# A change to a kernel

A Trainium2 kernel in raw Bass. Each change is traced through the code before it is run; then its result is given, and at the end why.

## The inputs

From the reference program:

~~~python
D_MODEL = 1024
BATCH = 1
SEQ = 512
DEPTH = 2
EXPAND = 2
D_INNER = EXPAND * D_MODEL
HEAD_DIM = 64
ROPE_THETA = 500000.0
ROPE_DIM = HEAD_DIM // 4
BLOCK = 128
EPS = 1e-6
DA_WIDTH = D_INNER // 2
DA_VDIM = 2 * HEAD_DIM
DA_HEADS = DA_WIDTH // DA_VDIM
HG_WIDTH = D_INNER - DA_WIDTH
HG_EXPAND = 128
HG_HEADS = HG_WIDTH // HG_EXPAND
HG_CHUNK = 64
SW_HEADS = D_INNER // HEAD_DIM
SW_KV_HEADS = SW_HEADS // 8
SW_WINDOW = 128
N_EVEN = (DEPTH + 1) // 2
N_ODD = DEPTH // 2
EVEN_SIZES = (DA_WIDTH, DA_WIDTH, DA_WIDTH, DA_WIDTH,
              HG_WIDTH, HG_WIDTH, HG_WIDTH, HG_WIDTH, HG_WIDTH)
ODD_SIZES = (D_INNER, SW_KV_HEADS * HEAD_DIM, SW_KV_HEADS * HEAD_DIM, D_INNER)
EVEN_IN = sum(EVEN_SIZES)
ODD_IN = sum(ODD_SIZES)
kernel_name = "hybrid_diffattn_hgrn2_swa_encoder"
_drawn_inputs = setup_inputs
def setup_inputs(seed: int = 0) -> dict:
    key = jax.random.key(seed)
    ks = jax.random.split(key, 16)
    f32 = jnp.float32
    nrm = lambda k, shp, sc: jax.random.normal(k, shp, f32) * sc
    return {
        "x": nrm(ks[0], (BATCH, SEQ, D_MODEL), 1.0),
        "norm_even": 1.0 + nrm(ks[1], (N_EVEN, D_MODEL), 0.02),
        "w_in_even": nrm(ks[2], (N_EVEN, D_MODEL, EVEN_IN), D_MODEL ** -0.5),
        "lambda_qk": nrm(ks[3], (N_EVEN, 4, HEAD_DIM), 0.1),
        "subln_w": 1.0 + nrm(ks[4], (N_EVEN, DA_VDIM), 0.02),
        "hgrn_norm_w": 1.0 + nrm(ks[5], (N_EVEN, HG_EXPAND), 0.02),
        "hgrn_lb_logits": nrm(ks[6], (2, N_EVEN, HG_WIDTH), 0.5),
        "w_out_even": nrm(ks[7], (N_EVEN, D_INNER, D_MODEL), D_INNER ** -0.5),
        "norm_odd": 1.0 + nrm(ks[8], (N_ODD, D_MODEL), 0.02),
        "w_in_odd": nrm(ks[9], (N_ODD, D_MODEL, ODD_IN), D_MODEL ** -0.5),
        "sink_logits": nrm(ks[10], (N_ODD, SW_HEADS), 0.5),
        "w_out_odd": nrm(ks[11], (N_ODD, D_INNER, D_MODEL), D_INNER ** -0.5),
        "final_norm": 1.0 + nrm(ks[12], (D_MODEL,), 0.02),
    }
def setup_inputs(seed=0):
    import zlib
    import numpy as np
    out = dict(_drawn_inputs(seed))
    spreads = {}
    factors = {'norm_even': 3.165,
     'lambda_qk': 8.0,
     'subln_w': 8.0,
     'hgrn_norm_w': 6.455,
     'norm_odd': 8.0,
     'sink_logits': 8.0,
     'final_norm': 2.893}
    for name, (base, spread) in spreads.items():
        noise = np.random.default_rng([zlib.crc32(name.encode()), seed]).standard_normal(out[name].shape)
        drawn = base * np.exp(spread * noise) if base else spread * noise
        out[name] = __import__('jax').numpy.asarray(drawn.astype(out[name].dtype))
    for name, factor in factors.items():
        out[name] = (out[name] * factor).astype(out[name].dtype)
    return out
~~~

## The kernel

This version passes the check below. Parts that the changes do not touch are left out, as marked.

~~~python
from contextlib import ExitStack
import numpy as np
import concourse.bass as bass
from concourse import mybir
ALU = mybir.AluOpType
ACT = mybir.ActivationFunctionType
AX_X = mybir.AxisListType.X
F32 = mybir.dt.float32
F32R = mybir.dt.float32r
BF16 = mybir.dt.bfloat16
U8 = mybir.dt.uint8
P = 128
SEQ = 512
DM = 1024
KT = DM // P
DI = 2 * DM
HD = 64
ROPE = HD // 4
NC = SEQ // P
HEADS = 8
PAIRS = 16
# ... lines 22 to 25 left out
SCALE = HD ** -0.5
LAM_INIT = 0.8 - 0.6 * 1.0
EPS = 1e-6
MASKED = -1e30
EXP_LOG = "natural_log_exp_and_others"
DMA = 16
SWAP = list(range(ROPE // 2, ROPE)) + list(range(ROPE // 2)) + list(range(ROPE, 32))
class Count:
    def __init__(self, sem, per=0, lead=0, unit=1):
        self.sem, self.per, self.lead, self.unit = sem, per, lead, unit
    def at(self, h, n):
        return self.unit * (self.lead + self.per * h + n)
    def due(self, h, n):
        return not isinstance(self.at(h, n), int) or self.at(h, n) > 0
# ... lines 40 to 47 stand in the diff
        return self.t[at]
def split_product(pe, out, hi, lo, moving_hi, moving_lo, start, stop):
    pe.matmul(out, hi, moving_hi, start=start, stop=False)
# ... lines 51 to 78 stand in the diff
    def __init__(self, nc, ctx, name, xT, w, scaled, rstd, hH, hL):
        sem = lambda s: Count(ctx.enter_context(nc.semaphore(f"{name}_{s}")))
        self.scaled_to, self.high, self.low = map(sem, ("scaled", "high", "low"))
        self.xT, self.w, self.scaled, self.rstd, self.hH, self.hL = xT, w, scaled, rstd, hH, hL
    def highs(self, act):
        for k in range(KT):
            act.wait_ge(self.scaled_to.sem, self.scaled_to.at(0, k + 1))
            act.activation(self.hH[:, k], self.scaled[:, k % 2], ACT.Copy).then_inc(self.high.sem, 1)
    def scale(self, dve):
        for k in range(KT + 1):
            if k < KT:
                if k >= 2:
                    dve.wait_ge(self.high.sem, self.high.at(0, k - 1))
                    dve.wait_ge(self.low.sem, self.low.at(0, k - 1))
                dve.scalar_tensor_tensor(out=self.scaled[:, k % 2], in0=self.xT[:, k], scalar=self.w[:, k:k + 1],
                                         in1=self.rstd, op0=ALU.mult, op1=ALU.mult).then_inc(self.scaled_to.sem, 1)
            if k >= 1:
                dve.wait_ge(self.high.sem, self.high.at(0, k))
                dve.tensor_tensor(self.hL[:, k - 1], self.scaled[:, (k - 1) % 2], self.hH[:, k - 1].bitcast(F32),
                                  ALU.subtract).then_inc(self.low.sem, 1)
    def project(self, pe, parts, banks):
        for k in range(KT):
            pe.wait_ge(self.low.sem, self.low.at(0, k + 1))
            for (w_hi, w_lo), bank in zip(parts, banks):
                mm = split_product(pe, bank[:], w_hi[:, k], w_lo[:, k], self.hH[:, k], self.hL[:, k],
# ... lines 104 to 115 stand in the diff
        parts = sb("parts", [P, 2, SEQ], F32R)
# ... lines 117 to 123 left out
        vt = sb("vt", [P, SEQ])
# ... lines 125 to 132 left out
        soft = sb("soft", [P, 2, SEQ])
        decay = sb("decay", [P, 2, SEQ])
        scaled = sb("scaled", [P, 2, 2, SEQ])
        attT = sb("attT", [P, 2560])
# ... lines 137 to 143 left out
        att = attT[:, 0:NC * SEQ].rearrange("p (s t) -> p s t", s=NC)
        att_diag = attT[:, :].rearrange("p (c w) -> p c w", w=SEQ + P)[:, :, 0:P]
# ... lines 146 to 152 stand in the diff
        x_landed = [sem(f"x_landed{i}", unit=DMA) for i in range(2)]
        landed = sem("constants_landed", unit=DMA)
# ... lines 155 to 157 left out
        ready = sem("constants_ready")
        lam_steps = sem("lambda_steps")
        w_in_sem = [sem(f"weights{i}_landed", 3, 1, unit=DMA) for i in range(3)]
        w_high, w_low = sem("weights_high", 9, 3), sem("weights_low", 9, 3)
# ... lines 162 to 165 left out
        summed = sem("decays_summed", 2 * NC)
# ... lines 167 to 171 left out
        squared = sem("squared", 2, -1)
        rooted = sem("rooted", 2, -1)
# ... lines 174 to 179 left out
        place_go = sem("place_go")
# ... lines 181 to 187 stand in the diff
        def bank_of(n):
            return PB[(n - 1) % 3], (n - 1) // 3 + 1
        def near(ap, l, first=0):
# ... lines 191 to 202 left out
        def final(h, first=HEADS - 1):
# ... lines 204 to 206 left out
        def out_bank(h, j):
            if final(h, HEADS):
                return (O, o_use(h, j // 2 + 2)) if j % 2 == 0 else (W, j // 2 + 1)
            if final(h) and j >= 4:
                return {4: (W, 3), 5: (PB[1], 3), 6: (W, 4), 7: (PB[2], 3)}[j]
# ... lines 212 to 218 stand in the diff
            sp.dma_start(eye[:], eye_d).then_inc(x_landed[0].sem, DMA)
            for i in range(2):
                for a in range(2):
                    part = x[2 * a * P:2 * (a + 1) * P, i * SEQ:(i + 1) * SEQ].rearrange("(t p) d -> p t d", p=P)
                    sp.dma_start(x_tiles[a][:, :, i * SEQ:(i + 1) * SEQ], part).then_inc(x_landed[i].sem, DMA)
# ... lines 224 to 227 left out
            def load(h, n):
                if w_low.due(h, n - 3):
                    sp.wait_ge(w_low.sem, w_low.at(h, n - 3))
                sp.sem_inc(load_go.sem, 1)
                head = h + 1 if n > 6 else h
                col = SECTION[(n - 1) % 9 + 1] * DM + head * P
                s = (n + 2) % 3
                sp.dma_start(w_raw[s][:], w_cols[:, :, bass.ds(col, P)]).then_inc(w_in_sem[s].sem, DMA)
# ... lines 236 to 242 stand in the diff
                sp.sem_inc(load_go.sem, 1)
                row = m * DM + h * P
                sp.dma_start(o_raw[:], w_out[bass.ds(row, P), :]).then_inc(o_in.sem, DMA)
# ... lines 246 to 253 left out
            def move_k(h):
                sp.wait_ge(roped.sem, roped.at(h, 10))
                for c in range(2):
                    for twice in range(2):
                        sp.dma_start(ks[HD * twice:HD * twice + HD, c, :, :].bitcast(F32),
                                     parts[HD * c:HD * c + HD, :, :].bitcast(F32)).then_inc(k_moved.sem, DMA)
# ... lines 260 to 265 left out
            def iteration(h, last):
# ... lines 267 to 276 left out
                if not last:
                    load(h, 12)
                    move_q(h)
                    move_k(h)
            iteration(0, False)
# ... lines 282 to 287 stand in the diff
            pe.sem_inc(W.full.sem, 1)
            for k in range(KT):
# ... lines 290 to 293 left out
                for t in range(NC):
                    mm = pe.transpose(S[k % 2][:, t * P:(t + 1) * P], x_tiles[t // 2][:, t % 2, k * P:(k + 1) * P],
# ... lines 296 to 302 stand in the diff
                    pe.wait_ge(w_low.sem, w_low.at(h, n))
# ... lines 304 to 456 left out
# ... lines 457 to 463 stand in the diff
            for k in range(0, KT, 2):
                act.wait_ge(x_turned.sem, x_turned.at(0, k + 1))
                act.activation(xT[:, k], S[0][:], ACT.Copy).then_inc(x_kept[0].sem, 1)
# ... lines 467 to 472 left out
            def high(h, n):
                s = (n + 2) % 3
                act.wait_ge(w_in_sem[s].sem, w_in_sem[s].at(h, (n + 2) // 3))
                bank, use = bank_of(n - 3)
                if bank.full.due(h, use):
                    act.wait_ge(bank.full.sem, bank.full.at(h, use))
                act.activation(w_hi[s][:], w_raw[s][:], ACT.Copy).then_inc(w_high.sem, 1)
# ... lines 480 to 503 left out
            def root(h, use, n):
                act.wait_ge(T.full.sem, T.full.at(h, use))
                if (y_da if n == 1 else y_hg).due(h, 0 if n == 1 else 1):
                    act.wait_ge((y_da if n == 1 else y_hg).sem, (y_da if n == 1 else y_hg).at(h, 0 if n == 1 else 1))
                act.activation(rstd[:], T[:], ACT.Ln, bias=eps, scale=1.0 / P).then_inc(T.free.sem, 1)
                act.wait_ge(T.free.sem, T.free.at(h, use))
                act.activation(rstd[:], rstd[:], ACT.Exp, scale=-0.5).then_inc(rooted.sem, 1)
# ... lines 511 to 521 left out
            def keep_values(h, use, into, out_use):
                act.wait_ge(T.full.sem, T.full.at(h, use))
                if O.full.due(h, out_use):
                    act.wait_ge(O.full.sem, O.full.at(h, out_use))
                act.activation(into[:, :, :].rearrange("p c f -> p (c f)"), T[:], ACT.Copy).then_inc(T.free.sem, 1)
# ... lines 527 to 531 left out
            def silu(h, n, into):
                bank, use = bank_of(n)
                act.wait_ge(bank.full.sem, bank.full.at(h, use))
                act.activation(into[:], bank[:], ACT.Silu).then_inc(bank.free.sem, 1)
# ... lines 536 to 579 left out
            def keep_vt(h, n, turned_use):
# ... lines 581 to 584 left out
                act.activation(vt[:], bank[:], ACT.Copy).then_inc(bank.free.sem, 1)
# ... lines 586 to 592 stand in the diff
            act.activation(lam_e, lam_e, ACT.Exp).then_inc(lam_steps.sem, 1)
            high(0, 1)
# ... lines 595 to 598 left out
            def iteration(h, first, last):
# ... lines 600 to 627 left out
                silu(h, 6, gate_a)
                act.preload_act_table_set(EXP_LOG)
# ... lines 630 to 636 stand in the diff
# ... lines 637 to 661 left out
            root(HEADS, 0, 1)
# ... lines 663 to 670 stand in the diff
            dve.sem_inc(W.free.sem, 1)
            for at, value in ((ones, 1.0), (eps, EPS), (gf[:, :, 0:1], 0.0), (gb[:, :, 0:1], 0.0)):
                dve.memset(at, value).then_inc(ready.sem, 1)
# ... lines 674 to 856 left out
            def low(h, n):
                s = (n + 2) % 3
                dve.wait_ge(w_high.sem, w_high.at(h, n))
                dve.tensor_tensor(w_lo[s][:], w_raw[s][:], w_hi[s][:].bitcast(F32),
                                  ALU.subtract).then_inc(w_low.sem, 1)
# ... lines 862 to 879 left out
            def iteration(h, first, last):
# ... lines 881 to 910 left out
# ... lines 911 to 917 stand in the diff
# ... lines 918 to 951 left out
# ... lines 952 to 966 stand in the diff
        o_hi, o_lo = sb("o_hi2", [P, 2, DM], F32R), sb("o_lo2", [P, 2, DM], F32R)
        y = sb("y2", [P, 2, 2, SEQ], F32R)
        parts = sb("parts2", [P, 2, SEQ], F32R)
# ... lines 970 to 974 left out
        summed = sb("summed", [P, SEQ])
        spread = sb("spread", [P, 2 * NC, HD])
        gate = sb("gate2", [P, 2, SEQ])
        gated = sb("gated", [P, 2, SEQ])
        vt = sb("vt2", [P, SEQ])
        turned = sb("turned2", [P, 2, SEQ])
        soft = sb("soft2", [P, 2, SEQ])
        small = sb("small2", [P, 64])
        sink, neg_sink = sb("sink", [P, 2 * PAIRS]), sb("neg_sink", [P, 2 * PAIRS])
        row_squares, row_rstd = sb("row_squares", [P, NC, 2]), sb("row_rstd", [P, NC])
        band_raw = sb("band_raw", [P, 2, P])
        band, eye_b = sb("band", [P, 2, P], BF16), sb("eye_b", [P, P], BF16)
        w_final = soft[:, :, :].rearrange("p a t -> p (a t)")
        rows = [w[:, :, :].rearrange("p k c -> p (k c)") for w in w_raw]
# ... lines 989 to 1012 stand in the diff
# ... lines 1013 to 1015 left out
        row_turned, row_squared, row_rooted = ([sem(f"pair{p}_rows_{what}") for p in range(2)]
# ... lines 1017 to 1023 stand in the diff
                 (1, 0): ((PB[0], 4), (T[0], 9)), (1, 1): ((T[1], 9), (PB[1], 3))}
        TWO = {(0, 0): (O, 4), (0, 2): (S[0], 9), (0, 4): (S[1], 9), (0, 6): (W, 11),
               (1, 0): (PB[0], 4), (1, 2): (T[0], 9), (1, 4): (T[1], 9), (1, 6): (PB[1], 3)}
# ... lines 1027 to 1033 stand in the diff
            lo, hi = max(0, t - 1), min(NC - 1, t + 1)
# ... lines 1035 to 1037 left out
        def turn_of(half, steady):
            return 5 * half + 1 if steady else 10
# ... lines 1040 to 1057 stand in the diff
                    sp.wait_ge(o_low.sem, o_low.at(h, m - 1))
                sp.sem_inc(load_go.sem, 1)
                row = m * DM + h * P
                sp.dma_start(o_raw[:, m], w_out[bass.ds(row, P), :]).then_inc(o_in[m].sem, DMA)
            def load_last(m):
                s, n = m, 3 + m
                sp.wait_ge(w_low.sem, w_low.at(HEADS - 1, n - SLOTS))
                row = m * DM + (HEADS - 1) * P
                sp.dma_start(w_raw[s][:, :, :].rearrange("p k c -> p (k c)"),
                             w_out[row:row + P, :]).then_inc(w_in_sem[s].sem, DMA)
            def move_q(h, half, roped_to):
                sp.wait_ge(roped.sem, roped.at(h, roped_to))
                for c in range(2):
                    for i in range(2):
                        sp.dma_start(qs[HD * i:HD * i + HD, half, c, :].bitcast(F32),
                                     parts[HD * c:HD * c + HD, i, :].bitcast(F32)).then_inc(q_moved.sem, DMA)
            def move_k(g, roped_to):
                sp.wait_ge(roped.sem, roped.at(0, roped_to))
                for c in range(2):
                    to = ks[:, (2 * g + c) * 2 * SEQ:(2 * g + c + 1) * 2 * SEQ].rearrange("p (i t) -> p i t", i=2)
# ... lines 1078 to 1088 stand in the diff
# ... lines 1089 to 1105 left out
            iteration(0, True, False)
# ... lines 1107 to 1114 stand in the diff
                    sp.wait_ge(kept.sem, kept.at(0, 2 * t + i + 1))
                    sp.dma_start(out[t * P:(t + 1) * P, i * SEQ:(i + 1) * SEQ],
                                 rows[t][:, i * SEQ:(i + 1) * SEQ]).then_inc(stores.sem, DMA)
            sp.wait_ge(stores.sem, stores.at(0, 2 * NC))
        @block.tensor
        def _(pe):
            def proj(h, n, first=0, end=KT):
                bank, use = bank_of(n)
                if first == 0:
                    if w_low.due(h, n):
# ... lines 1125 to 1131 stand in the diff
                if end == KT:
# ... lines 1133 to 1189 left out
            def turn_values(g):
                pe.wait_ge(PB[1].free.sem, PB[1].free.at(0, g - 2))
                if v_kept.due(0, g):
                    pe.wait_ge(v_kept.sem, v_kept.at(0, g))
# ... lines 1194 to 1200 stand in the diff
            proj(0, -1)
            turn_values(1)
            proj(0, 0)
            pe.wait_ge(ready.sem, ready.at(0, 3))
            pe.wait_ge(v_kept.sem, v_kept.at(0, 2))
            pe.wait_ge(k_moved.sem, k_moved.at(0, 8))
            def half_step(h, half, group, group_before, zeroth, last):
                n = 1 if half == 0 else 3
                before, h_before = 1 - half, (h if half else h - 1)
# ... lines 1210 to 1265 left out
                    mm.then_inc(bank.full.sem, 1)
            def add_first_part(j, bank):
                pe.wait_ge(y_low.sem, y_low.at(HEADS - 1, 1))
                pe.wait_ge(w_low.sem, w_low.at(HEADS - 1, 3))
                split_product(pe, bank[:], w_hi[0][:, j], w_lo[0][:, j], parts[:, 0], parts[:, 1],
                              False, True).then_inc(bank.full.sem, 1)
            def two_tiles(p, j):
                h, (bank, use) = HEADS - 1, TWO[p, j]
                pe.wait_ge(pair_low.sem, pair_low.at(0, p + 1))
                pe.wait_ge(w_low.sem, w_low.at(h, 4))
                pe.wait_ge(bank.free.sem, bank.free.at(h, use - 1))
                for i in range(2):
                    to = bank[:, pair(i)]
                    if j < 6:
                        split_product(pe, to, w_hi[0][:, j + i], w_lo[0][:, j + i], parts[:, 0, pair(p)],
                                      parts[:, 1, pair(p)], True, False)
                    mm = split_product(pe, to, w_hi[1][:, j + i], w_lo[1][:, j + i], y[:, 1, 0, pair(p)],
                                       y[:, 1, 1, pair(p)], j >= 6, True)
                mm.then_inc(bank.full.sem, 1)
            def last_values(t):
                lo, n = window(t)
                if t == 2:
                    pe.wait_ge(PB[1].free.sem, PB[1].free.at(HEADS - 1, 1))
# ... lines 1289 to 1359 left out
        @block.scalar
# ... lines 1361 to 1370 stand in the diff
                act.wait_ge(o_in[m].sem, o_in[m].at(h, 1))
                act.wait_ge(W.full.sem, W.full.at(h, 10))
                act.activation(o_hi[:, m], o_raw[:, m], ACT.Copy).then_inc(o_high.sem, 1)
            def soft_max(h, half, t):
                _, n = window(t)
# ... lines 1376 to 1397 left out
            def high_y(h, half):
                act.wait_ge(scaled_y.sem, scaled_y.at(h, half + 1))
                act.wait_ge(W.full.sem, W.full.at(h, 10))
                act.activation(y[:, half, 0], gated[:, half], ACT.Copy).then_inc(y_high.sem, 1)
            def exp_sink(h, half):
# ... lines 1403 to 1434 stand in the diff
                if not first:
                    high_turn(h_before, before, 3)
# ... lines 1437 to 1440 left out
                if half:
                    high(h, 4)
                    high(h, 5)
                soft_max(h, half, 0)
# ... lines 1445 to 1451 stand in the diff
                if not half:
                    high(h, 3)
# ... lines 1454 to 1532 left out
# ... lines 1533 to 1544 stand in the diff
# ... lines 1545 to 1547 left out
                dve.tensor_tensor(turned[:, 0], bank[:], rope[:, 0], ALU.mult).then_inc(roped.sem, 1)
# ... lines 1549 to 1579 left out
            def keep_values(g):
                dve.wait_ge(v_high.sem, v_high.at(0, g + 1))
                dve.tensor_tensor(v[:, :, 2 * g:2 * g + 2, 1], T[0][:].rearrange("p (c e f) -> p c e f", e=2, f=HD),
                                  v[:, :, 2 * g:2 * g + 2, 0].bitcast(F32), ALU.subtract).then_inc(v_kept.sem, 1)
# ... lines 1584 to 1616 left out
            def add_out(h, js, use):
                for j in js:
                    dve.wait_ge(W.full.sem, W.full.at(h, use))
                    dve.wait_ge(W.free.sem, W.free.at(h, use - 1))
# ... lines 1621 to 1627 stand in the diff
            def low_out(h, m):
# ... lines 1629 to 1644 stand in the diff
                out = lambda j: zeroth or add_out(h, [4 * half + j], 5 * half + 2 + j)
                if not first:
# ... lines 1647 to 1670 left out
# ... lines 1671 to 1676 stand in the diff
# ... lines 1677 to 1679 left out
                if last:
                    low(h, 4)
                elif not half:
# ... lines 1683 to 1688 stand in the diff
# ... lines 1689 to 1804 left out
def hybrid_encoder(nc, x, norm_even, w_in_even, lambda_qk, subln_w, hgrn_norm_w, w_out_even, norm_odd, w_in_odd,
                   sink_logits, w_out_odd, final_norm, rope_d, levels_d, eye_d, band_d, out):
    with ExitStack() as ctx:
        sb = lambda name, shape, dt=F32: ctx.enter_context(nc.sbuf_tensor(name, shape, dt))
        xT = sb("xT", [P, KT, SEQ])
        eye, ones, eps = sb("eye", [P, P]), sb("ones", [P, P]), sb("eps", [P, 1])
        rope = sb("rope", [P, 2, SEQ])
# ... lines 1812 to 1823 stand in the diff
    ang = np.arange(SEQ, dtype=f32)[None, :] * inv[:, None].astype(f32)
    cos, sin = np.cos(ang).astype(f32), np.sin(ang).astype(f32)
    rope = np.zeros((P, 2, SEQ), f32)
# ... lines 1827 to 1836 left out
    band = np.stack([np.where(k >= q, 0.0, MASKED), np.where(k <= q, 0.0, MASKED)], 1).astype(f32)
# ... lines 1838 to 1862 left out
~~~

## The check

Each version is built for the chip and then run in the instruction-level simulator with its race detector on. The run must end, and the outputs must be finite and agree with the reference within bounds. A version can fail by a data race, a semaphore race, a deadlock, NaN or inf, wrong values, a read of memory that it has not written, or a refusal by the build. The simulator fills memory that was never written with NaN and refuses most reads of bytes that still belong to an earlier tile. The race detector takes semaphore waits and drains, with what follows from them, as order. Queue order serves between TensorE's matmuls and transposes, except in the row-tile case below; on another engine it does not order a compute instruction's write after an earlier compute instruction's read, whatever the distance. It also counts as data races, when nothing orders them, two engines on one PSUM bank and 32-partition quadrant, reads included; two matmuls from different row tiles of one tiling mode into one bank and quadrant; and two Pool instructions in which different Q7 cores both read or both write the same 16 partitions, the cores being counted from each operand's start partition. A wait on an engine's compute instruction covers its earlier compute instructions. Most reads of SBUF or PSUM bytes last written under another tensor's name are refused, padding included.

## Change 1, to the kernel above

~~~diff
--- before.py
+++ after.py
@@ -40,8 +40,8 @@
 def chunked(ap, width=P):
     return ap.rearrange("p (c w) -> p c w", w=width)
 class Bank:
-    def __init__(self, nc, ctx, name, per=0, lead=0):
-        self.t = ctx.enter_context(nc.psum_tensor(f"bank_{name}", [P, SEQ], F32))
+    def __init__(self, nc, ctx, name, per=0, lead=0, tensor=None):
+        self.t = ctx.enter_context(nc.psum_tensor(f"bank_{name}", [P, SEQ], F32)) if tensor is None else tensor
         self.full = Count(ctx.enter_context(nc.semaphore(f"{name}_full")), per, lead)
         self.free = Count(ctx.enter_context(nc.semaphore(f"{name}_free")), per, lead)
     def __getitem__(self, at):
@@ -51,28 +51,30 @@
     pe.matmul(out, hi, moving_lo, start=False, stop=False)
     return pe.matmul(out, lo, moving_hi, start=False, stop=stop)
 class Root:
-    def __init__(self, nc, ctx, name, xT, ones, eps, squares, rstd, bank):
+    def __init__(self, nc, ctx, name, xT, ones, eps, squares, rstd):
         sem = lambda s: Count(ctx.enter_context(nc.semaphore(f"{name}_{s}")))
         self.squared, self.added, self.summed = map(sem, ("squared", "added", "summed"))
         self.logged, self.rooted = map(sem, ("logged", "rooted"))
-        self.xT, self.ones, self.eps, self.squares, self.rstd, self.bank = xT, ones, eps, squares, rstd, bank
+        self.xT, self.ones, self.eps, self.squares, self.rstd = xT, ones, eps, squares, rstd
     def square(self, act, k):
-        if k >= 4:
-            act.wait_ge(self.added.sem, self.added.at(0, max(1, k - 4)))
-        act.activation(self.squares[k % 4], self.xT[:, k], ACT.Square).then_inc(self.squared.sem, 1)
+        slots = len(self.squares)
+        if k >= slots:
+            act.wait_ge(self.added.sem, self.added.at(0, max(1, k - slots)))
+        act.activation(self.squares[k % slots], self.xT[:, k], ACT.Square).then_inc(self.squared.sem, 1)
     def add(self, dve, k):
         dve.wait_ge(self.squared.sem, self.squared.at(0, k + 1))
         if k == 1:
             dve.tensor_tensor(self.rstd, self.squares[0], self.squares[1], ALU.add).then_inc(self.added.sem, 1)
         else:
             dve.wait_ge(self.added.sem, self.added.at(0, k - 1))
-            dve.tensor_tensor(self.rstd, self.rstd, self.squares[k % 4], ALU.add).then_inc(self.added.sem, 1)
-    def sum(self, pe):
+            dve.tensor_tensor(self.rstd, self.rstd, self.squares[k % len(self.squares)],
+                              ALU.add).then_inc(self.added.sem, 1)
+    def sum(self, pe, bank):
         pe.wait_ge(self.added.sem, self.added.at(0, KT - 1))
-        pe.matmul(self.bank[:], self.ones, self.rstd, start=True, stop=True).then_inc(self.summed.sem, 1)
-    def root(self, act):
+        pe.matmul(bank[:], self.ones, self.rstd, start=True, stop=True).then_inc(self.summed.sem, 1)
+    def root(self, act, bank):
         act.wait_ge(self.summed.sem, self.summed.at(0, 1))
-        act.activation(self.rstd, self.bank[:], ACT.Ln, bias=self.eps, scale=1.0 / DM).then_inc(self.logged.sem, 1)
+        act.activation(self.rstd, bank[:], ACT.Ln, bias=self.eps, scale=1.0 / DM).then_inc(self.logged.sem, 1)
         act.wait_ge(self.logged.sem, self.logged.at(0, 1))
         act.activation(self.rstd, self.rstd, ACT.Exp, scale=-0.5).then_inc(self.rooted.sem, 1)
 class Scale:
@@ -104,12 +106,41 @@
                                    k == 0, k == KT - 1)
                 if k == KT - 1:
                     mm.then_inc(bank.full.sem, 1)
+class Unscaled:
+    def __init__(self, nc, ctx, name, xT, w, hH, hL):
+        sem = lambda s: Count(ctx.enter_context(nc.semaphore(f"{name}_{s}")))
+        self.high, self.low = map(sem, ("high", "low"))
+        self.xT, self.w, self.hH, self.hL = xT, w, hH, hL
+    def split_high(self, act, k):
+        act.activation(self.hH[:, k], self.xT[:, k], ACT.Copy, scale=self.w[:, k:k + 1]).then_inc(self.high.sem, 1)
+    def split_low(self, dve, k):
+        dve.wait_ge(self.high.sem, self.high.at(0, k + 1))
+        dve.scalar_tensor_tensor(out=self.hL[:, k], in0=self.xT[:, k], scalar=self.w[:, k:k + 1],
+                                 in1=self.hH[:, k].bitcast(F32), op0=ALU.mult,
+                                 op1=ALU.subtract).then_inc(self.low.sem, 1)
+class Handover:
+    def __init__(self, nc, ctx, xT, wn, ones, eps, rstd):
+        self.hH = ctx.enter_context(nc.sbuf_tensor("hH", [P, KT, SEQ], F32R))
+        self.hL = ctx.enter_context(nc.sbuf_tensor("hL", [P, KT, SEQ], F32R))
+        tensors = [ctx.enter_context(nc.psum_tensor(f"bank_proj{b}", [P, SEQ], F32)) for b in range(2)]
+        self.tensors = tensors
+        self.PB = [Bank(nc, ctx, f"odd_proj{b}", 2, 2 + b, tensors[b]) for b in range(2)]
+        self.raw = Unscaled(nc, ctx, "unscaled", xT, wn[:, 1], self.hH, self.hL)
+        self.rms = Root(nc, ctx, "rms_next", xT, ones, eps, None, rstd)
+        self.w_landed = [Count(ctx.enter_context(nc.semaphore(f"odd_weights{i}_landed")), 1,
+                               (1, 1, 2, 1)[i], DMA) for i in range(4)]
+    def project(self, pe, w_hi, w_lo, bank, tiles):
+        for k in tiles:
+            pe.wait_ge(self.raw.low.sem, self.raw.low.at(0, k + 1))
+            mm = split_product(pe, bank[:], w_hi[:, k], w_lo[:, k], self.hH[:, k], self.hL[:, k], k == 0, k == KT - 1)
+            if k == KT - 1:
+                mm.then_inc(bank.full.sem, 1)
 def even_layer(nc, w_raw, w_hi, w_lo, wn, rstd, xT, eye, ones, rope, eps, x, w_in, w_out, norm, lam, subln, hgw,
-               rope_d, levels_d, eye_d, w_in_next, norm_next):
+               rope_d, levels_d, eye_d, w_in_next, norm_next, over):
     with ExitStack() as ctx:
         sb = lambda name, shape, dt=F32: ctx.enter_context(nc.sbuf_tensor(name, shape, dt))
         sem = lambda name, *a, **k: Count(ctx.enter_context(nc.semaphore(name)), *a, **k)
-        hH, hL = sb("hH", [P, KT, SEQ], F32R), sb("hL", [P, KT, SEQ], F32R)
+        hH, hL = over.hH, over.hL
         o_raw = sb("o_raw", [P, DM])
         o_hi, o_lo = sb("o_hi", [P, 2, DM], F32R), sb("o_lo", [P, 2, DM], F32R)
         y = sb("y", [P, 2, 2, SEQ], F32R)
@@ -146,7 +177,7 @@
         key_sum = attT[:, NC * SEQ:2560]
         mask_raw = scaled[:, :, :, :].rearrange("p a b t -> p (a b t)")[:, 0:LEVELS * P].rearrange(
             "p (l t) -> p l t", t=P)
-        PB = [Bank(nc, ctx, f"proj{b}", 3, 1) for b in range(3)]
+        PB = [Bank(nc, ctx, f"proj{b}", 3, 1, (*over.tensors, None)[b]) for b in range(3)]
         S = [Bank(nc, ctx, "score0", 10, 0), Bank(nc, ctx, "score1", 9, 0)]
         O, W = Bank(nc, ctx, "out", 6, -4), Bank(nc, ctx, "wide", 4, -3)
         T = Bank(nc, ctx, "turn", 8, 0)
@@ -181,7 +212,8 @@
         load_go = sem("load_go")
         near_exp, near_scaled = sem("near_decays", LEVELS), sem("near_scaled", LEVELS)
         squares = (turned[:, 0], turned[:, 1], decay[:, 0], decay[:, 1])
-        rms, rms_next = (Root(nc, ctx, name, xT, ones, eps, squares, rstd[:], T) for name in ("rms", "rms_next"))
+        rms, rms_next = Root(nc, ctx, "rms", xT, ones, eps, squares, rstd[:]), over.rms
+        rms_next.squares = [chunked(attT[:, 0:4 * SEQ], SEQ)[:, i] for i in range(4)] + list(squares)
         nrm = Scale(nc, ctx, "norm_even", xT, wn[:, 0], soft, rstd[:], hH, hL)
         w_cols, w_next = (w.rearrange("(k p) n -> p k n", p=P) for w in (w_in, w_in_next))
         SECTION = {1: 5, 2: 6, 3: 7, 4: 4, 5: 8, 6: 3, 7: 0, 8: 1, 9: 2}
@@ -212,7 +244,7 @@
             return (W, j // 2 + 1) if j % 2 == 0 else (O, j // 2 + 2)
         last_hi = ks[:, :, :, :].rearrange("p c i t -> p (c i t)").rearrange("p (m d) -> p m d", m=2)
         last_lo = [tile[:, :, :].rearrange("p i t -> p (i t)") for tile in (qs, parts)]
-        last_y = hH[:, 0:2]
+        last_y = w_hi[2][:, :, :].rearrange("p k c -> p (k c)").rearrange("p (i t) -> p i t", i=2)
         block = ctx.enter_context(nc.Block())
         @block.sync
         def _(sp):
@@ -236,7 +268,12 @@
             def load_next(n):
                 sp.wait_ge(w_low.sem, w_low.at(HEADS - 1, n - 3))
                 s, col = n - 7, ODD_FIRST[n - 7]
-                sp.dma_start(w_raw[s][:], w_next[:, :, col:col + P]).then_inc(w_in_sem[s].sem, DMA)
+                count = over.w_landed[s] if n == 9 else w_in_sem[s]
+                sp.dma_start(w_raw[s][:], w_next[:, :, col:col + P]).then_inc(count.sem, DMA)
+            def load_odd(i):
+                sp.wait_ge(w_low.sem, w_low.at(HEADS - 1, 7 + i))
+                col = (DI + 3 * P, 0)[i]
+                sp.dma_start(w_raw[i][:], w_next[:, :, col:col + P]).then_inc(over.w_landed[i].sem, DMA)
             def load_out(h, m):
                 if o_low.due(h, m):
                     sp.wait_ge(o_low.sem, o_low.at(h, m))
@@ -282,6 +319,8 @@
             with sp.Fori(1, HEADS - 1) as h:
                 iteration(h, False)
             iteration(HEADS - 1, True)
+            for i in range(2):
+                load_odd(i)
         @block.tensor
         def _(pe):
             pe.sem_inc(O.full.sem, 1)
@@ -296,7 +335,7 @@
                                       eye[:])
                 mm.then_inc(x_turned.sem, 1)
             pe.wait_ge(ready.sem, ready.at(0, 4))
-            rms.sum(pe)
+            rms.sum(pe, T)
             def proj(h, n, first=0, end=KT):
                 bank, use = bank_of(n)
                 if first == 0:
@@ -457,7 +496,8 @@
             sum_squares(HEADS, 0, 1)
             out_tiles(HEADS - 1, [6, 7])
             out_tiles(HEADS, range(8))
-            rms_next.sum(pe)
+            over.project(pe, w_hi[0], w_lo[0], over.PB[0], range(KT))
+            over.project(pe, w_hi[1], w_lo[1], over.PB[1], range(2))
         @block.scalar
         def _(act):
             act.preload_act_table_set(EXP_LOG)
@@ -586,7 +626,7 @@
             high(0, -2)
             high(0, -1)
             act.wait_ge(ready.sem, ready.at(0, 4))
-            rms.root(act)
+            rms.root(act, T)
             nrm.highs(act)
             high(0, 0)
             act.wait_ge(lam_steps.sem, lam_steps.at(0, 2))
@@ -630,7 +670,8 @@
                 if not last:
                     keep_mix(h, 3)
                 high_out(h, 0)
-                high(h, 9)
+                if not last:
+                    high(h, 9)
                 square(h, 6, 2)
                 keep_far(h, 1)
                 near_decays(h, 0)
@@ -663,8 +704,8 @@
             for j in range(KT):
                 bank, use = out_bank(HEADS, j)
                 act.wait_ge(bank.free.sem, bank.free.at(HEADS, use))
+                over.raw.split_high(act, j)
                 rms_next.square(act, j)
-            rms_next.root(act)
         @block.vector
         def _(dve):
             dve.sem_inc(O.free.sem, 1)
@@ -911,7 +952,8 @@
                 near_differences(h, 0)
                 near_differences(h, 1)
                 low_out(h, 0)
-                low(h, 9)
+                if not last:
+                    low(h, 9)
                 near_scale(h, 0)
                 near_differences(h, 2)
                 near_scale(h, 1)
@@ -952,15 +994,17 @@
             add_out(HEADS - 1, [6, 7])
             for j in range(KT):
                 add_out(HEADS, [j])
-                if j >= 2:
-                    rms_next.add(dve, j - 1)
-            rms_next.add(dve, KT - 1)
-def odd_layer(nc, w_raw, w_hi, w_lo, wn, rstd, xT, eye, ones, rope, eps, w_in, w_out, norm_out, sink_d, band_d, out):
+                if j >= 1:
+                    over.raw.split_low(dve, j - 1)
+            over.raw.split_low(dve, KT - 1)
+            for j in range(1, KT):
+                rms_next.add(dve, j)
+def odd_layer(nc, w_raw, w_hi, w_lo, rstd, xT, eye, rope, eps, w_in, w_out, norm_out, sink_d, band_d, out, over):
     with ExitStack() as ctx:
         sb = lambda name, shape, dt=F32: ctx.enter_context(nc.sbuf_tensor(name, shape, dt))
         sem = lambda name, *a, **k: Count(ctx.enter_context(nc.semaphore(name)), *a, **k)
         SLOTS = 4
-        hH, hL = sb("hH2", [P, KT, SEQ], F32R), sb("hL2", [P, KT, SEQ], F32R)
+        hH, hL = over.hH, over.hL
         w_raw = w_raw + [sb("w_raw3", [P, KT, P])]
         w_hi, w_lo = w_hi + [sb("w_hi3", [P, KT, P], F32R)], w_lo + [sb("w_lo3", [P, KT, P], F32R)]
         o_raw = sb("o_raw2", [P, 2, DM])
@@ -989,24 +1033,26 @@
         swapped = vt[:].rearrange("p (t q) -> p t q", q=P)
         row_max, neg_max = small[:, 0:16], small[:, 16:32]
         row_sum, weight = small[:, 32:48], small[:, 48:64]
-        PB = [Bank(nc, ctx, f"odd_proj{b}", 2, 3) for b in range(2)]
+        PB = over.PB
         S = [Bank(nc, ctx, f"odd_score{a}", 8) for a in range(2)]
-        T = [Bank(nc, ctx, f"odd_turn{a}", 8) for a in range(2)]
+        T = [Bank(nc, ctx, f"odd_turn{a}", 8, a) for a in range(2)]
         O, W = Bank(nc, ctx, "odd_out", 4), Bank(nc, ctx, "odd_wide", 10, -9)
         ready, landed = sem("odd_constants_ready"), sem("odd_constants_landed", unit=DMA)
-        w_in_sem = [sem(f"odd_weights{i}_landed", 1, (1, 1, 0, 1)[i], unit=DMA) for i in range(SLOTS)]
+        w_in_sem = over.w_landed
         load_go = sem("odd_load_go")
-        w_high, w_low = sem("odd_weights_high", 4, 3), sem("odd_weights_low", 4, 3)
+        w_high, w_low = sem("odd_weights_high", 4, 4), sem("odd_weights_low", 4, 4)
         o_in = [sem(f"odd_out_weights{m}_landed", 1, 0, unit=DMA) for m in range(2)]
         o_high, o_low = sem("odd_out_weights_high", 2), sem("odd_out_weights_low", 2)
         peak, neg_peak = sem("odd_row_max", 16), sem("odd_neg_row_max", 8)
         roped = sem("odd_roped", 10, 15)
         k_moved, q_moved = sem("odd_k_moved", unit=DMA), sem("odd_q_moved", 8, 4, unit=DMA)
         v_turned, v_kept = sem("odd_v_turned"), sem("odd_v_kept")
+        rope_scaled = sem("rope_scaled")
         sink_shift, sink_exp = sem("sink_shifted", 2), sem("sink_exp", 2)
         weighed = sem("weighed", 4)
         probs_high = [sem(f"turned_probs_high{a}", 8) for a in range(2)]
         swap, added = sem("halves_swapped", 8), sem("halves_added", 4)
+        opened = sem("gate_opened", 2)
         spread_out = sem("weights_spread", 2)
         scaled_y, y_high, y_low = sem("odd_y_scaled", 2), sem("odd_y_high", 2), sem("odd_y_low", 2)
         v_high = sem("values_high")
@@ -1017,7 +1063,6 @@
                                                for what in ("turned", "squared", "rooted"))
         kept = sem("rows_kept")
         final_landed, stores = sem("final_norm_landed", unit=DMA), sem("stored", unit=DMA)
-        nrm = Scale(nc, ctx, "norm_odd", xT, wn[:, 1], soft, rstd[:], hH, hL)
         ROWS = {(0, 0): (S[0], 10), (1, 0): (S[1], 10), (0, 1): (W, 12), (1, 1): (O, 5),
                 (2, 0): (T[0], 10), (3, 0): (PB[0], 5), (2, 1): (T[1], 10), (3, 1): (PB[1], 4)}
         ADDED = {(0, 0): ((O, 4), (S[0], 9)), (0, 1): ((S[1], 9), (W, 11)),
@@ -1027,7 +1072,11 @@
         pair = lambda p: slice(2 * P * p, 2 * P * (p + 1))
         w_cols = w_in.rearrange("(k p) n -> p k n", p=P)
         def bank_of(n):
-            return PB[(n - 1) % 2], (n - 1) // 2 + 1
+            if n == -5:
+                return PB[0], -1
+            return (T[1], 0) if n == -3 else (PB[(n - 1) % 2], (n - 1) // 2 + 1)
+        def slot(n):
+            return (n + 5) % 3 if n <= 0 else (n + 2) % SLOTS
         def key_head(h, half):
             return 2 * half + h // 4
         def window(t):
@@ -1040,18 +1089,16 @@
         block = ctx.enter_context(nc.Block())
         @block.sync
         def _(sp):
-            sp.dma_start(sink[:], sink_d.broadcast_to([P, 2 * PAIRS])).then_inc(landed.sem, DMA)
-            sp.dma_start(band_raw[:], band_d).then_inc(landed.sem, DMA)
             def load(h, n):
-                if w_low.due(h, n - SLOTS):
-                    sp.wait_ge(w_low.sem, w_low.at(h, n - SLOTS))
+                if n != 1:
+                    sp.wait_ge(w_low.sem, w_low.at(h, n - (SLOTS if n > 0 else 3)))
                 sp.sem_inc(load_go.sem, 1)
                 gates = DI + 4 * P
-                if n <= 0:
-                    col = {-2: DI + 3 * P, -1: 0, 0: gates}[n]
+                if n == 0:
+                    col = gates
                 else:
                     col = (KT * P, gates + KT * P, P, gates + P)[(n - 1) % 4] + (h + (n - 1) // 4) * P
-                s = (n + 5) % SLOTS
+                s = slot(n)
                 sp.dma_start(w_raw[s][:], w_cols[:, :, bass.ds(col, P)]).then_inc(w_in_sem[s].sem, DMA)
             def load_out(h, m):
                 if o_low.due(h, m - 1):
@@ -1078,11 +1125,12 @@
                     for i in range(2):
                         sp.dma_start(to[HD * i:HD * i + HD].bitcast(F32),
                                      parts[HD * c:HD * c + HD, :, :].bitcast(F32)).then_inc(k_moved.sem, DMA)
-            for n in range(-2, 1):
-                load(0, n)
             load(0, 1)
+            load(0, 0)
+            sp.dma_start(sink[:], sink_d.broadcast_to([P, 2 * PAIRS])).then_inc(landed.sem, DMA)
+            sp.dma_start(band_raw[:], band_d).then_inc(landed.sem, DMA)
+            move_k(0, -10)
             load(0, 2)
-            move_k(0, -10)
             move_k(1, -5)
             move_q(0, 0, 0)
             def iteration(h, zeroth, last):
@@ -1107,8 +1155,6 @@
             with sp.Fori(1, HEADS - 1) as h:
                 iteration(h, False, False)
             iteration(HEADS - 1, False, True)
-            sp.wait_ge(nrm.high.sem, nrm.high.at(0, KT))
-            sp.wait_ge(nrm.low.sem, nrm.low.at(0, KT))
             sp.dma_start(w_final, norm_out.broadcast_to([P, DM])).then_inc(final_landed.sem, DMA)
             for t in range(NC):
                 for i in range(2):
@@ -1125,7 +1171,7 @@
                         pe.wait_ge(w_low.sem, w_low.at(h, n))
                     if bank.free.due(h, use - 1):
                         pe.wait_ge(bank.free.sem, bank.free.at(h, use - 1))
-                s = (n + 5) % SLOTS
+                s = slot(n)
                 for k in range(first, end):
                     mm = split_product(pe, bank[:], w_hi[s][:, k], w_lo[s][:, k], hH[:, k], hL[:, k],
                                        k == 0, k == KT - 1)
@@ -1194,7 +1240,9 @@
                 for c in range(NC):
                     mm = pe.transpose(T[0][:, c * P:(c + 1) * P], vt[:, c * P:(c + 1) * P], eye[:])
                 mm.then_inc(v_turned.sem, 1)
-            nrm.project(pe, [(w_hi[s], w_lo[s]) for s in range(2)], PB)
+            over.project(pe, w_hi[1], w_lo[1], PB[1], range(2, 4))
+            over.rms.sum(pe, O)
+            over.project(pe, w_hi[1], w_lo[1], PB[1], range(4, KT))
             proj(0, -3)
             turn_values(0)
             proj(0, -2)
@@ -1361,10 +1409,10 @@
         def _(act):
             act.preload_act_table_set(EXP_LOG)
             def high(h, n):
-                s = (n + 5) % SLOTS
-                act.wait_ge(w_in_sem[s].sem, w_in_sem[s].at(h, (n + 3) // SLOTS))
-                bank, use = bank_of(n - SLOTS)
-                if bank.full.due(h, use):
+                s = slot(n)
+                act.wait_ge(w_in_sem[s].sem, w_in_sem[s].at(h, (n + 2) // SLOTS))
+                if n not in (-3, 1):
+                    bank, use = bank_of(n - (SLOTS if n > 1 else 3))
                     act.wait_ge(bank.full.sem, bank.full.at(h, use))
                 act.activation(w_hi[s][:], w_raw[s][:], ACT.Copy).then_inc(w_high.sem, 1)
             def high_out(h, m):
@@ -1403,32 +1451,24 @@
                 act.wait_ge(sink_shift.sem, sink_shift.at(h, half + 1))
                 at = weight[:, 8 * half:8 * half + 8]
                 act.activation(at, at, ACT.Exp).then_inc(sink_exp.sem, 1)
-            def silu(h, n, half, zeroth=False):
+            def silu(h, n, half):
                 bank, use = bank_of(n)
-                act.wait_ge(bank.full.sem, bank.full.at(h, use))
-                if n == 2 and not zeroth:
-                    act.wait_ge(W.free.sem, W.free.at(h, turn_of(0, True)))
-                act.activation(gate[:, half], bank[:], ACT.Silu).then_inc(bank.free.sem, 1)
-            nrm.highs(act)
-            high(0, -2)
-            high(0, -1)
-            def take_values(g):
-                act.wait_ge(PB[1].full.sem, PB[1].full.at(0, g - 2))
-                if v_turned.due(0, g):
-                    act.wait_ge(v_turned.sem, v_turned.at(0, g))
-                act.activation(vt[:], PB[1][:], ACT.Copy).then_inc(PB[1].free.sem, 1)
+                act.wait_ge(bank.free.sem, bank.free.at(h, use))
+                act.activation(gate[:, half], gate[:, half], ACT.Silu).then_inc(opened.sem, 1)
             def keep_values(g):
                 act.wait_ge(v_turned.sem, v_turned.at(0, g + 1))
                 act.activation(v[:, :, 2 * g:2 * g + 2, 0], T[0][:].rearrange("p (c e f) -> p c e f", e=2, f=HD),
                                ACT.Copy).then_inc(v_high.sem, 1)
-            take_values(0)
+            high(0, -3)
+            over.rms.root(act, O)
+            high(0, -2)
+            high(0, 1)
+            high(0, -1)
             high(0, 0)
-            high(0, 1)
             keep_values(0)
-            take_values(1)
             high(0, 2)
             keep_values(1)
-            silu(0, 0, 0, True)
+            silu(0, 0, 0)
             def half_step(h, half, zeroth, last):
                 before, h_before = 1 - half, (h if half else h - 1)
                 first, outs = zeroth and not half, not zeroth and not half
@@ -1445,7 +1485,7 @@
                 if not first:
                     spread_weight(h_before, before)
                     swap_halves(h_before, before, 1)
-                    silu(h_before, 4 - 2 * half, half, zeroth)
+                    silu(h_before, 4 - 2 * half, half)
                 high_turn(h, half, 0)
                 act.preload_act_table_set(EXP_LOG)
                 soft_max(h, half, 1)
@@ -1533,12 +1573,22 @@
             root_rows(1)
         @block.vector
         def _(dve):
-            nrm.scale(dve)
-            dve.wait_ge(landed.sem, landed.at(0, 2))
-            dve.tensor_scalar(neg_sink[:], sink[:], -1.0, None, ALU.mult).then_inc(ready.sem, 1)
-            dve.tensor_copy(band[:], band_raw[:]).then_inc(ready.sem, 1)
-            dve.tensor_copy(eye_b[:], eye[:]).then_inc(ready.sem, 1)
-            dve.wait_ge(ready.sem, ready.at(0, 3))
+            def scale_rope():
+                dve.wait_ge(over.rms.rooted.sem, over.rms.rooted.at(0, 1))
+                for i in range(2):
+                    dve.tensor_tensor(rope[:, i], rope[:, i], rstd[:], ALU.mult).then_inc(rope_scaled.sem, 1)
+                dve.wait_ge(rope_scaled.sem, rope_scaled.at(0, 2))
+            def take_values(g):
+                dve.wait_ge(PB[1].full.sem, PB[1].full.at(0, g - 2))
+                if v_turned.due(0, g):
+                    dve.wait_ge(v_turned.sem, v_turned.at(0, g))
+                dve.tensor_tensor(vt[:], PB[1][:], rstd[:], ALU.mult).then_inc(PB[1].free.sem, 1)
+            def scale_gate(h, n, half, weight_use=None):
+                bank, use = bank_of(n)
+                dve.wait_ge(bank.full.sem, bank.full.at(h, use))
+                if weight_use is not None:
+                    dve.wait_ge(W.free.sem, W.free.at(h, weight_use))
+                dve.tensor_tensor(gate[:, half], bank[:], rstd[:], ALU.mult).then_inc(bank.free.sem, 1)
             def rotate(h, n):
                 bank, use = bank_of(n)
                 i = {-5: -15, -3: -10, -1: -5, 1: 0, 3: 5}[n]
@@ -1621,7 +1671,7 @@
                     dve.tensor_tensor(xT[:, j], xT[:, j], W[:], ALU.add).then_inc(W.free.sem, 1)
                     use += 1
             def low(h, n):
-                s = (n + 5) % SLOTS
+                s = slot(n)
                 dve.wait_ge(w_high.sem, w_high.at(h, n))
                 dve.tensor_tensor(w_lo[s][:], w_raw[s][:], w_hi[s][:].bitcast(F32),
                                   ALU.subtract).then_inc(w_low.sem, 1)
@@ -1629,16 +1679,26 @@
                 dve.wait_ge(o_high.sem, o_high.at(h, m + 1))
                 dve.tensor_tensor(o_lo[:, m], o_raw[:, m], o_hi[:, m].bitcast(F32),
                                   ALU.subtract).then_inc(o_low.sem, 1)
+            low(0, -3)
+            scale_rope()
+            rotate(0, -5)
             low(0, -2)
-            rotate(0, -5)
+            low(0, 1)
+            take_values(0)
             low(0, -1)
+            dve.wait_ge(landed.sem, landed.at(0, 2))
+            dve.tensor_scalar(neg_sink[:], sink[:], -1.0, None, ALU.mult).then_inc(ready.sem, 1)
+            dve.tensor_copy(band[:], band_raw[:]).then_inc(ready.sem, 1)
+            dve.tensor_copy(eye_b[:], eye[:]).then_inc(ready.sem, 1)
+            dve.wait_ge(ready.sem, ready.at(0, 3))
+            low(0, 0)
             rotate(0, -3)
-            low(0, 0)
-            low(0, 1)
             keep_values(0)
+            take_values(1)
+            low(0, 2)
             rotate(0, -1)
             keep_values(1)
-            low(0, 2)
+            scale_gate(0, 0, 0)
             def half_step(h, half, zeroth, last):
                 before, h_before = 1 - half, (h if half else h - 1)
                 first, use = zeroth and not half, turn_of(half, not zeroth)
@@ -1671,6 +1731,8 @@
                 out(0)
                 if last:
                     low(h, 3)
+                if not zeroth:
+                    scale_gate(h, 2 * half + 2, 1 - half, use)
                 add_halves(h, half, 0)
                 out(1)
                 maxima(h, half, 3)
@@ -1683,6 +1745,8 @@
                     low(h, 3)
                 else:
                     low(h, 6)
+                if zeroth:
+                    scale_gate(h, 2 * half + 2, 1 - half, None if first else use)
                 out(3)
             def iteration(h, zeroth, last):
                 half_step(h, 0, zeroth, last)
@@ -1812,12 +1876,12 @@
         rstd, wn = sb("rstd", [P, SEQ]), sb("wn", [P, 2, KT])
         w_raw = [sb(f"w_raw{i}", [P, KT, P]) for i in range(3)]
         w_hi, w_lo = ([sb(f"w_{part}{i}", [P, KT, P], F32R) for i in range(3)] for part in ("hi", "lo"))
+        over = Handover(nc, ctx, xT, wn, ones[:], eps[:], rstd[:])
         even_layer(nc, w_raw, w_hi, w_lo, wn, rstd, xT, eye, ones[:], rope, eps[:], x, w_in_even,
                    w_out_even, norm_even, lambda_qk, subln_w,
-                   hgrn_norm_w, rope_d, levels_d, eye_d, w_in_odd, norm_odd)
-        odd_layer(nc, w_raw, w_hi, w_lo, wn, rstd, xT, eye, ones[:], rope, eps[:], w_in_odd,
-                  w_out_odd, final_norm, sink_logits,
-                  band_d, out)
+                   hgrn_norm_w, rope_d, levels_d, eye_d, w_in_odd, norm_odd, over)
+        odd_layer(nc, w_raw, w_hi, w_lo, rstd, xT, eye, rope, eps[:], w_in_odd, w_out_odd, final_norm, sink_logits,
+                  band_d, out, over)
 def constants():
     f32 = np.float32
     inv = f32(500000.0) ** (-np.arange(0, ROPE, 2, dtype=f32) / f32(ROPE))
~~~

### Trace

1. The diff, hunk by hunk.
- `Bank` takes an existing tensor. `Root` takes its bank at call time and any number of square slots.
- `Unscaled` writes hH/hL from xT times w. `Handover` owns hH, hL, two PSUM tensors, the odd PB counts and `w_landed` with leads (1, 1, 2, 1).
- Even layer: shared hH/hL and PB tensors; `last_y` moves to w_hi[2]; `load_next(9)` counts on `over.w_landed[2]`; `load_odd` fills w_raw[0] and w_raw[1]; the last `high(h, 9)` and `low(h, 9)` go; PE projects early into PB[0] and PB[1]; ACT and DVE split xT unscaled.
- Odd layer: weight leads become 4; the new `slot(n)` replaces `(n + 5) % SLOTS`; rstd is applied in rope, `take_values` and `scale_gate`; loads, highs and lows are reordered; `silu` works in place on gate.
- The calls pass `over`.

2. Is the arithmetic of unscaled projection right? rstd depends on the token only, the free axis of every projected bank. Multiplying rope, vt and gate by rstd therefore gives the old scaling. K and Q both pass through the scaled rope. `sum` writes the sum over partitions into O and `root` reads O. The algebra closes.

3. Is `last_y` in w_hi[2] safe? [P, KT, P] holds 1024 fp32 per partition, which is 2 by 512. The old `high(7, 9)` would have written w_hi[2]; it is now skipped when last, and the odd `high(0, -3)` follows the layer's end. The shape matches and the removed writer was the conflicting one.

4. The squares: eight slots, four in attT[:, 0:2048] and four in turned/decay. With `slots` = 8 and k at most 7, the `added` wait in `square` never applies. `add` at k=1 writes rstd, and k=2 waits added >= 1. The sum closes at `added` = 7. The four added slots hold 2048 columns of the 2560 in attT.

5. Early odd weight counts. `load_next(9)` gives w_landed[2] = 16. `high(0, -3)` uses slot (2)%3 = 2 and waits 2 + (-1)//4 = 2 - 1 = 1 unit, met. n=-2: slot 0, unit 1, from `load_odd(0)`. n=-1: slot 1, unit 1. n=0: slot 2, unit 2. n=1: slot 3, unit 1 + 3//4 = 1. n=2: slot 0, unit 1 + 4//4 = 2. With lead 4, `w_low.at(0, -3)` = 1, and the DVE order -3, -2, 1, -1, 0, 2 needs checking.

6. The order -3, -2, 1, -1, 0, 2 does not follow n. ACT runs -3, -2, 1, -1, 0, 2 as well. DVE's `low(0, 1)` waits w_high >= 5, which is reached after ACT's fifth high (n=0). ACT's `high(0, 0)` waits the bank of n=-3, T[1].full, from PE `proj(0, -3)`, which waits w_low >= 1. That is met by `low(0, -3)`. `high(0, -1)` waits `bank_of(-4)` = PB[1], use (-5)//2 + 1 = -2, so 2 + 1 - 2 = 1, from `over.project`. `high(0, -2)` waits PB[0] use -1, value 2 - 1 = 1. No cycle shows here. `proj(0, -1)` waits w_low >= 3, which `low(0, 1)` already reaches as the third low; but `low(0, 1)` waited w_high >= 5, and slot 1's low comes fourth.

7. Does `proj(0, -1)` then read w_lo[1] too early? `bank_of(-1)` is PB[0], whose free wait is use -1, given by `rotate(0, -5)`, and that precedes `low(0, -1)`. PE waits before it include `turn_values(0)`, which waits PB[1].free after `take_values(0)`, also before `low(0, -1)`. The omitted condition around `w_low` at lines 1125 to 1131 may alter the wait, so this place stays open.

8. Steady slots. New `slot`: n=1→3, n=2→0, n=3→1, n=4→2, n=5→3, n=6→0. The old `(n + 5) % 4` gave n=1→2, n=2→3, n=3→0, n=4→1. Each load in the loop follows `slot(n)`, and `load` waits `n - 4`, the same slot. For a middle head h=3, n=6: slot 0, ACT waits 1 + 3 + 8//4 = 6 units. Loads to slot 0 by then are n=-2, n=2 and n=6 of heads 0 to 3, six in all. The steady trip agrees.

9. Which fixed slot numbers remain? `load_last(m)` is unchanged: `s, n = m, 3 + m`, a wait on `w_low.at(HEADS - 1, n - SLOTS)`, and a write to w_raw[m]. Formerly n=3 was slot 0 and n=4 slot 1, so s = m was right. Now n=3 is slot 1 and n=4 slot 2. `add_first_part` and `two_tiles` still read w_hi[0] and w_hi[1].

10. What does w_raw[0] hold when `load_last(0)` is issued? It holds n=2 of head 7, loaded as `load(6, 6)`, because `slot(6)` = 0. `load_last(0)` waits `w_low.at(7, -1)` = 4 + 28 - 1 = 31, that is `low(6, 3)`. The reader of slot 0 is `low(6, 6)`, count 34. Nothing in the wait covers `high(6, 6)`, `low(6, 6)`, or even the landing of `load(6, 6)`. The Trainium skill's DMA page says two DMAs through one engine are not ordered and only the full semaphore count orders them.

11. Could a Q move between them order it? `move_q` waits `roped`, from a rotation. In DVE's half step, `low(h, 6)` stands just before the closing `out(3)`, so a roped wait for that half step probably does not cover `low(6, 6)`. The calls of `load_last` are left out. A call after a move for head 7's half 1 would be ordered; a call in the place of `load(h, 3)` would not be. The function's own wait assumes the latter.

12. If no race is met, does the last head finish? `low(7, 4)` waits w_high = 4 + 28 + 4 = 36, so `high(7, 4)` must run. It waits w_landed[2] at 2 + 7 + 6//4 = 10 units. Loads to slot 2 are n=-3, n=0 and n=4 of heads 0 to 6, nine. `load_last(1)` increments w_landed[1]. The tenth unit never comes, so ACT stops there. This is certain, though later than step 10.

13. Does the shared w_landed[0] add a further fault? `high(6, 6)` waits 9 units, and `load_last(0)` can add to the same count while `load(6, 6)` is in flight. It is the same missing order on a semaphore.

14. Forecast: the version does not survive the last head. The deadlock of step 12 holds on every schedule that gets there. The overwrite of w_raw[0] while head 6's weights for n=6 are still to be read comes earlier in time, and no printed wait orders it. The detector should report that access before the hang, with the hang as the nearest alternative, since the call site is omitted.

Verdict before the run: it fails with a data race (chance of passing: 3 in 100).

### Result

The version failed with a data race.

~~~text
RaceCondition: Single-core race (core 0)
READ(w_lo1) without proper synchronization with prior op WRITE(w_lo1) which is DVE instruction #1130, but this READ is only synchronized with DVE instructions through #1129.
Prior Instruction I-6773 : DVE TensorTensor wait:S[odd_weights_high]>=3 out=[dt.float32r@w_lo1_set:[[1024, 128], [1, 1024]]] in=[dt.float32@w_raw1_set:[[1024, 128], [1, 1024]], dt.float32@w_hi1_set:[[1024, 128], [1, 1024]]] op=AluOpType.subtract  update:S[odd_weights_low]++1
Current Instruction I-4004 :  PE Matmult out=[dt.float32@bank_proj0_set:[[512, 128], [1, 512]]] in=[dt.float32r@hH_set:[[4096, 128], [1, 512]], dt.float32r@w_lo1_set:[[1024, 128], [1, 128]]] start_tensor_calc=False stop_tensor_calc=False tile_size=(128, 128) tile_position=(0, 0) 
~~~

## Trying a fix

Step 6: I-6773, DVE #1130 with `odd_weights_high`>=3, is `low(0, -1)` writing w_lo1; I-4004 is `proj(0, -1)`, whose count 3 `low(0, 1)` already gave. Calls must follow n, as `at` counts. Steps 9 to 12: `load_last` and its two printed readers need slots 1 and 2.

~~~diff
--- before.py
+++ after.py
@@ -1108,5 +1108,5 @@
                 sp.dma_start(o_raw[:, m], w_out[bass.ds(row, P), :]).then_inc(o_in[m].sem, DMA)
             def load_last(m):
-                s, n = m, 3 + m
+                s, n = m + 1, 3 + m
                 sp.wait_ge(w_low.sem, w_low.at(HEADS - 1, n - SLOTS))
                 row = m * DM + (HEADS - 1) * P
@@ -1316,5 +1316,5 @@
                 pe.wait_ge(y_low.sem, y_low.at(HEADS - 1, 1))
                 pe.wait_ge(w_low.sem, w_low.at(HEADS - 1, 3))
-                split_product(pe, bank[:], w_hi[0][:, j], w_lo[0][:, j], parts[:, 0], parts[:, 1],
+                split_product(pe, bank[:], w_hi[1][:, j], w_lo[1][:, j], parts[:, 0], parts[:, 1],
                               False, True).then_inc(bank.full.sem, 1)
             def two_tiles(p, j):
@@ -1326,7 +1326,7 @@
                     to = bank[:, pair(i)]
                     if j < 6:
-                        split_product(pe, to, w_hi[0][:, j + i], w_lo[0][:, j + i], parts[:, 0, pair(p)],
+                        split_product(pe, to, w_hi[1][:, j + i], w_lo[1][:, j + i], parts[:, 0, pair(p)],
                                       parts[:, 1, pair(p)], True, False)
-                    mm = split_product(pe, to, w_hi[1][:, j + i], w_lo[1][:, j + i], y[:, 1, 0, pair(p)],
+                    mm = split_product(pe, to, w_hi[2][:, j + i], w_lo[2][:, j + i], y[:, 1, 0, pair(p)],
                                        y[:, 1, 1, pair(p)], j >= 6, True)
                 mm.then_inc(bank.full.sem, 1)
@@ -1463,7 +1463,7 @@
             over.rms.root(act, O)
             high(0, -2)
-            high(0, 1)
             high(0, -1)
             high(0, 0)
+            high(0, 1)
             keep_values(0)
             high(0, 2)
@@ -1684,5 +1684,4 @@
             rotate(0, -5)
             low(0, -2)
-            low(0, 1)
             take_values(0)
             low(0, -1)
@@ -1693,4 +1692,5 @@
             dve.wait_ge(ready.sem, ready.at(0, 3))
             low(0, 0)
+            low(0, 1)
             rotate(0, -3)
             keep_values(0)
~~~

Highs and lows now run -3, -2, -1, 0, 1, 2, so counts 1 to 6 name their own weights. `high(0, 0)` waits only for `proj(0, -3)`, which needs count 1, so no cycle arises. At the end w_landed[1] reaches 9 units and w_landed[2] reaches 10, as the last highs ask. A left-out reader with a fixed slot, or a gate hazard that the first race hid, remains possible; a pass is somewhat more likely than not. Chance of passing: 66 in 100.

The patched version passed the check.

The run confirms that the six hunks pass together; no run tested the slot hunks alone, and the patched version was not run on a chip. It cures the fault, giving up the early place of `high(0, 1)` and `low(0, 1)`. The forecast's "waits only for `proj(0, -3)`" is false: `high(0, 0)` also waits for two units of `w_landed[2]`. "Calls must follow n" is too strong: changed counts would serve too.

## Why change 1 failed

A count names a writer only by issue order; that rule comes from the code. Before the change the lows ran in the order of n, -2, -1, 0, 1, which protected these reads. The Trainium skill's overview calls unsynchronised access by two engines a real hazard: a chip could multiply stale low weights, though `proj(0, -2)` gives DVE time.

The trace in hindsight. The forecast was right, but for a wrong cause: step 14 expected the report on w_raw[0] at the last head, while the message names w_lo1 in the odd layer's opening. Step 6 had the real arithmetic. Step 7 left it open on "The omitted condition around `w_low`", and the forecast did not use it; the guard `if w_low.due(h, n)` and its wait are printed, and 3 > 0 makes it due. Steps 10 to 14 concern a second mismatch, `s, n = m, 3 + m` against `slot(3)` = 1 and `slot(4)` = 2. Its counts 31, 34, 36, 10 and 9 hold, but its timing and the certainty of the hang rest on left-out call sites. No run showed it by itself; the patched version does not have it.

To carry over. When a change reorders producers that share one counting semaphore, list them in issue order and check that each consumer's awaited count cannot be reached before the producer of its own buffer has finished, unless another wait orders the two.
